# A change to a kernel

A Trainium2 kernel in raw Bass for eight cores. Each change is traced through the code before it is run; then its result is given, and at the end why.

## The inputs

From the reference program:

~~~python
D_MODEL = 1024
BATCH = 8
SEQ = 2048
DEPTH = 2
N_META = 16
BLOCK = 128
META_PAD = BLOCK - N_META
HEAD_DIM = 64
ROPE_THETA = 10000.0
NORM_EPS = 1e-6
NEG_INF = -1e30
SWA_HEADS = D_MODEL // (2 * HEAD_DIM)
SWA_KV_HEADS = SWA_HEADS // 4
SWA_GROUP = SWA_HEADS // SWA_KV_HEADS
SWA_WINDOW = 128
SWA_WIDTH = SWA_HEADS * HEAD_DIM
SWA_KV_WIDTH = SWA_KV_HEADS * HEAD_DIM
CONV_CHANNELS = D_MODEL // 2
CONV_WIDTH = 31
CONV_LN_EPS = 1e-5
SB_HEADS = D_MODEL // HEAD_DIM
SB_WIDTH = SB_HEADS * HEAD_DIM
AB_SPLITS = (SWA_WIDTH, SWA_KV_WIDTH, SWA_KV_WIDTH, SWA_WIDTH, 2 * CONV_CHANNELS, CONV_CHANNELS)
AB_IN = sum(AB_SPLITS)
AB_MIX = SWA_WIDTH + CONV_CHANNELS
SB_SPLITS = (SB_WIDTH, SB_WIDTH, SB_WIDTH, SB_WIDTH)
SB_IN = sum(SB_SPLITS)
N_EVEN = (DEPTH + 1) // 2
N_ODD = DEPTH // 2
def setup_inputs(seed: int = 0) -> dict:
    key = jax.random.key(seed)
    ks = jax.random.split(key, 16)
    f32 = jnp.float32
    nrm = lambda k, s: jax.random.normal(k, s, dtype=f32)
    return {
        "x": nrm(ks[0], (BATCH, SEQ, D_MODEL)),
        "meta_tokens": nrm(ks[1], (N_META, D_MODEL)),
        "ab_pre_norm": 1.0 + 0.05 * nrm(ks[2], (N_EVEN, D_MODEL)),
        "ab_w_in": nrm(ks[3], (N_EVEN, D_MODEL, AB_IN)) * D_MODEL ** -0.5,
        "ab_sinks": nrm(ks[4], (N_EVEN, SWA_HEADS)),
        "ab_conv_w": nrm(ks[5], (N_EVEN, CONV_WIDTH, CONV_CHANNELS)) * CONV_WIDTH ** -0.5,
        "ab_conv_b": 0.02 * nrm(ks[6], (N_EVEN, CONV_CHANNELS)),
        "ab_conv_ln_g": 1.0 + 0.05 * nrm(ks[7], (N_EVEN, CONV_CHANNELS)),
        "ab_conv_ln_b": 0.02 * nrm(ks[8], (N_EVEN, CONV_CHANNELS)),
        "ab_w_pw2": nrm(ks[9], (N_EVEN, CONV_CHANNELS, CONV_CHANNELS)) * CONV_CHANNELS ** -0.5,
        "ab_w_out": nrm(ks[10], (N_EVEN, AB_MIX, D_MODEL)) * AB_MIX ** -0.5,
        "ab_post_norm": 1.0 + 0.05 * nrm(ks[11], (N_EVEN, D_MODEL)),
        "sb_pre_norm": 1.0 + 0.05 * nrm(ks[12], (N_ODD, D_MODEL)),
        "sb_w_in": nrm(ks[13], (N_ODD, D_MODEL, SB_IN)) * D_MODEL ** -0.5,
        "sb_w_out": nrm(ks[14], (N_ODD, SB_WIDTH, D_MODEL)) * SB_WIDTH ** -0.5,
        "sb_post_norm": 1.0 + 0.05 * nrm(ks[15], (N_ODD, D_MODEL)),
    }
~~~

## The kernel

This version passes the check below. Parts that the changes do not touch are left out, as marked.

~~~python
import numpy as np
from contextlib import ExitStack
import concourse.bass as bass
import concourse.mybir as mybir
from concourse.bass_utils import run_bass_kernel_spmd
F32 = mybir.dt.float32
BF16 = mybir.dt.bfloat16
AF = mybir.ActivationFunctionType
ALU = mybir.AluOpType
D = 1024
T = 2176
NB = 17
PAD = 112
SEQ = 2048
NEG = -240000.0
NEG_SB = -30000.0
W0C = 27 * 128
NT = 256
EPS = 1e-6
# ... lines 20 to 36 stand in the diff
NROWS = 1024 + 8
class Engine:
    def __init__(self, e):
        self.e = e
        self.seen = {}
    def wait_ge(self, sem, value):
        if value > self.seen.get(sem.name, 0):
            self.seen[sem.name] = value
            self.e.wait_ge(sem, value)
class Arena:
# ... lines 47 to 50 left out
    def f32(self, n):
        assert self.off + n <= self.n, ('SBUF arena overflow', self.off, n, self.n)
        a = self.ap[:, self.off:self.off + n]
        self.off += n
        return a
    def bf16(self, n):
        w = (n + 1) // 2
        return self.f32(w).bitcast(BF16)
    def mark(self):
        return self.off
    def reset(self, m):
        self.off = m
CHUNKS = [(b0, min(2, NB - b0)) for b0 in range(0, NB, 2)]
# ... lines 64 to 81 stand in the diff
    w0_d = dt('w0', [D, W0C])
    wpw2_d = dt('wpw2', [512, 512])
    wout0_d = dt('wout0', [D, D])
    w1_d = dt('w1', [8, D, 512])
    wout1_d = dt('wout1', [D, D])
    vecs_d = dt('vecs', [128, NVEC])
    rows_d = dt('rows', [128, NROW])
    cst_d = dt('cst', [128, NCD])
# ... lines 90 to 96 stand in the diff
        def sem(name):
            return st.enter_context(nc.semaphore(name))
        def bank(i):
            return ps[:, i * 512:(i + 1) * 512]
        def bankbf(i):
            return ps[:, i * 512:(i + 1) * 512].bitcast(BF16)
        h = A.f32(NB * D).rearrange('p (b d) -> p b d', b=NB)
        cst = A.bf16(NCB)
        vecs = A.f32(NVEC)
        rows = A.f32(NROWS)
        stat = A.f32(3 * 2 * NB)
# ... lines 108 to 111 left out
        ident = cst[:, K_ID:K_ID + 128]
        tri = cst[:, K_TRI:K_TRI + 128]
        comp = cst[:, K_COMP:K_COMP + 128]
# ... lines 115 to 134 left out
        pT = [A.bf16(512) for _ in range(3)]
# ... lines 136 to 138 left out
        ptmp = A.f32(512)
        sig = ropeA
        cs = A.f32(2 * NT).rearrange('p (k n) -> p k n', k=2)
# ... lines 142 to 164 stand in the diff
        d_cst, d_cstm, d_vecs, d_sink, d_rows = sem('d_cst'), sem('d_cstm'), sem('d_vecs'), sem('d_sink'), sem('d_rows')
        d_h = [sem('d_h%d' % b) for b in range(NB)]
        d_w0, d_wpw2, d_wout0, d_cs, d_w1, d_wout1, d_out = (sem('d_w0'), sem('d_wpw2'), sem('d_wout0'), sem('d_cs'),
                                                             sem('d_w1'), sem('d_wout1'), sem('d_out'))
        s_h0, s_ones, s_halo, s_esink = sem('s_h0'), sem('s_ones'), sem('s_halo'), sem('s_esink')
        s_nact, s_rs, s_xs, s_xT, s_xn = sem('s_nact'), sem('s_rs'), sem('s_xs'), sem('s_xT'), sem('s_xn')
        s_rot = sem('s_rot')
        s_rope, s_radd = sem('s_rope'), sem('s_radd')
        s_ga, s_v, s_sig, s_u, s_gb = sem('s_ga'), sem('s_v'), sem('s_sig'), sem('s_u'), sem('s_gb')
        s_sc, s_p, s_av, s_den, s_atok = sem('s_sc'), sem('s_p'), sem('s_av'), sem('s_den'), sem('s_atok')
        s_aT, s_mixa = sem('s_aT'), sem('s_mixa')
        s_dg, s_cv, s_acc, s_y, s_stat = sem('s_dg'), sem('s_cv'), sem('s_acc'), sem('s_y'), sem('s_stat')
        s_mean, s_var, s_rstd, s_z, s_cact, s_mixc = (sem('s_mean'), sem('s_var'), sem('s_rstd'), sem('s_z'),
                                                      sem('s_cact'), sem('s_mixc'))
# ... lines 179 to 187 stand in the diff
            e.dma_start(out=rows[:, RS_SINK:RS_SINK + 8], in_=rows_d[:, R_SINK:R_SINK + 8]).then_inc(d_sink, 16)
            sp_.wait_ge(s_h0, 1)
            e.dma_start(out=h[PAD:128, 0, :], in_=meta_d).then_inc(d_h[0], 16)
            for b in range(1, NB):
                e.dma_start(out=h[:, b, :], in_=x_d[(b - 1) * 128:b * 128, :]).then_inc(d_h[b], 16)
            e.dma_start(out=rows[:, 0:1024], in_=rows_d[:, R_GPOST0:R_GPOST0 + 1024]).then_inc(d_rows, 16)
            for ch, (b0, nb) in enumerate(CHUNKS):
                sp_.wait_ge(s_rope, 5 * ch)
                e.dma_start(out=cs[:, :, 0:nb * 128], in_=rope3[:, :, b0 * 128:(b0 + nb) * 128]).then_inc(d_cs, 16)
            sp_.wait_ge(s_oe, 2 * NB)
            e.dma_start(out=rows[:, 0:1024], in_=rows_d[:, R_GPOST1:R_GPOST1 + 1024]).then_inc(d_rows, 16)
            for b in range(1, NB):
                sp_.wait_ge(s_hadd, 2 * NB + 2 * b)
                e.dma_start(out=out_d[(b - 1) * 128:b * 128, :], in_=h[:, b, :]).then_inc(d_out, 16)
            sp_.wait_ge(d_out, 16 * (NB - 1))
# ... lines 203 to 209 stand in the diff
                e.dma_start(out=wpw2[:, kc, :], in_=wpw2_d[kc * 128:(kc + 1) * 128, :]).then_inc(d_wpw2, 16)
            for kc in range(8):
                e.dma_start(out=wout0[:, kc, :], in_=wout0_d[kc * 128:(kc + 1) * 128, :]).then_inc(d_wout0, 16)
            e.memset(ubuf[:, :, 0:30], 0.0).then_inc(s_halo, 4)
            e.memset(vext[:, :, :, 64:66], 1.0).then_inc(s_ones, 1)
            for ch, (b0, nb) in enumerate(CHUNKS):
                t0, nt = b0 * 128, nb * 128
                for i in range(5):
                    po.wait_ge(s_rope, 5 * ch + i + 1)
                    if i < 4:
                        po.wait_ge(s_sc, SC0[b0])
                        e.tensor_tensor(out=qT[:, i, 0:nt], in0=ropeA[:, 0:nt], in1=ropeB[:, 0:nt],
                                        op=ALU.add).then_inc(s_radd, 1)
                    else:
                        e.tensor_tensor(out=kT[:, t0:t0 + nt], in0=ropeA[:, 0:nt], in1=ropeB[:, 0:nt],
                                        op=ALU.add).then_inc(s_radd, 1)
                for i in range(4):
                    po.wait_ge(s_cv, 8 * (4 * ch + 4))
                    po.wait_ge(s_u, 4 * ch + i + 1)
                    e.tensor_copy(out=ubuf[:, i, 0:30], in_=ubuf[:, i, nt:nt + 30]).then_inc(s_halo, 1)
                for b in range(b0, b0 + nb):
                    for half in range(2):
                        po.wait_ge(s_oe, 2 * b + half + 1)
# ... lines 233 to 246 stand in the diff
                    hs = h[:, b, half * 512:(half + 1) * 512]
                    e.tensor_tensor(out=hs, in0=hs, in1=ptmp1[:, 0:512], op=ALU.add).then_inc(s_hadd, 1)
        def pe_program(e):
# ... lines 250 to 256 left out
            def norm_transposes(n, src, uses0):
                pe.wait_ge(s_xs, n + 1)
                pe.wait_ge(uses0[0], uses0[1])
                for kc in range(8):
                    m = e.transpose(out=bankbf(0)[:, kc * 128:(kc + 1) * 128], in_=src[:, kc * 128:(kc + 1) * 128], identity=ident)
                m.then_inc(s_xT, 1)
# ... lines 263 to 265 left out
            for ch, (b0, nb) in enumerate(CHUNKS):
                nt = nb * 128
# ... lines 268 to 274 left out
                for i in range(5):
                    bk = rotate()
# ... lines 277 to 280 left out
                for i in range(0, 4, 2):
                    bk = rotate()
# ... lines 283 to 285 left out
                for bi in range(nb):
                    bk = rotate()
# ... lines 288 to 292 left out
                def side_job(k):
                    bk = rotate()
# ... lines 295 to 298 left out
                    else:
                        i = 2 * (k - 4)
                        proj(bk, 0, C_GB + i)
                        proj(bk, 256, C_GB + i + 1).then_inc(s_rot, 1)
                        freed.append((s_gb, 4 * ch + i + 2))
                side = 0
                for bi in range(nb):
                    n = b0 + bi
                    kbs = [n] + ([n - 1] if n >= 2 else []) + ([0] if n >= 1 else [])
                    mcols = [K_MCUR0 if n == 0 else K_MCUR] + ([K_MPREV] if n >= 2 else []) + ([K_MMETA] if n >= 1 else [])
                    for g in range(2):
                        rhs_q = qT[g * 64:(g + 1) * 64, :, bi * 128:(bi + 1) * 128]
                        pe.wait_ge(s_radd, 5 * (ch + 1))
                        pe.wait_ge(d_cstm, 16)
                        sc = SC0[n] + g * len(kbs)
                        for ti, kb in enumerate(kbs):
                            pe.wait_ge(s_p, sc)
                            if bi == 0 and g == 0:
# ... lines 317 to 323 stand in the diff
                            if side < 6:
                                side_job(side)
                                side += 1
                        ob = bank(7)[:, 0:260].rearrange('p (i d) -> p i d', i=4)
# ... lines 328 to 331 left out
                        for i in range(4):
                            for ti, kb in enumerate(kbs):
                                m = e.matmul(out=ob[:, i, :], lhsT=pT[ti][:, i * 128:(i + 1) * 128], rhs=vext[:, kb, g, 0:65],
# ... lines 335 to 337 left out
                    pe.wait_ge(s_xn, b0 + nb)
# ... lines 339 to 345 left out
                for i in range(4):
                    bk = rotate()
# ... lines 348 to 369 left out
                for oc in range(4):
                    bk = rotate()
# ... lines 372 to 384 left out
                for bi in range(nb):
                    for half in range(2):
                        for c in range(8):
                            m = e.matmul(out=bank([(5, 6), (4, 7)][bi][half]), lhsT=mixT[:, c, bi * 128:(bi + 1) * 128],
                                         rhs=wout0[:, c, half * 512:(half + 1) * 512], start=c == 0, stop=c == 7)
# ... lines 390 to 496 stand in the diff
                        m = e.matmul(out=bank(u % 4), lhsT=mixT1[:, c, (b - 1) * 128:b * 128],
                                     rhs=wout1[:, c, half * 512:(half + 1) * 512], start=c == 0, stop=c == 7)
                    m.then_inc(s_op, 1)
        def act_program(e):
            ac = Engine(e)
            def norm_stats(n, src, junk_, d):
                sq, lg, rs = stat[:, n:n + 1], stat[:, 34 + n:35 + n], stat[:, 68 + n:69 + n]
                ac.wait_ge(d[0], d[1])
                e.activation(out=junk_, in_=src, func=AF.Square, accum_out=sq).then_inc(s_nact, 1)
                ac.wait_ge(s_nact, 2 * n + 1)
                e.activation(out=lg, in_=sq, func=AF.Ln, scale=1.0 / D, bias=EPS).then_inc(s_nact, 1)
                ac.wait_ge(s_nact, 2 * n + 2)
                e.activation(out=rs, in_=lg, func=AF.Exp, scale=-0.5).then_inc(s_rs, 1)
            def out_stats(n, banks, junk_):
                for half in range(2):
                    ac.wait_ge(s_op, 2 * n + half + 1)
# ... lines 513 to 522 left out
            for ch, (b0, nb) in enumerate(CHUNKS):
                nt = nb * 128
# ... lines 525 to 536 left out
                def side_job(k):
                    bk = [1, 2, 3][(ROT0[ch] + 7 + nb + k) % 3]
# ... lines 539 to 564 left out
                for i in range(4):
# ... lines 566 to 568 left out
                    bk = [1, 2, 3][(ROT0[ch] + 13 + nb + i) % 3]
                    ac.wait_ge(s_cv, 8 * (4 * ch + i + 1))
                    e.activation(out=acc[:, i, 0:nt], in_=bank(bk)[:, 0:nt], func=AF.Identity,
                                 bias=vecs[:, V_CB + i:V_CB + i + 1]).then_inc(s_acc, 1)
                    ac.wait_ge(s_acc, 4 * ch + i + 1)
                    ac.wait_ge(s_stat, 4 * ch)
                    e.activation(out=ybf[:, i, 0:nt], in_=acc[:, i, 0:nt], func=AF.Copy).then_inc(s_y, 1)
                    e.activation(out=ysq[:, i, 0:nt], in_=acc[:, i, 0:nt], func=AF.Square).then_inc(s_y, 1)
                ac.wait_ge(s_stat, 4 * ch + 4)
                ac.wait_ge(s_z, 4 * ch)
                e.activation(out=mean_sb[:, 0:nt], in_=bank(4)[:, 0:nt], func=AF.Copy).then_inc(s_mean, 1)
                ac.wait_ge(s_var, ch + 1)
                e.activation(out=var_sb[:, 0:nt], in_=var_sb[:, 0:nt], func=AF.Ln, bias=1e-5).then_inc(s_lnv, 1)
                ac.wait_ge(s_lnv, ch + 1)
                e.activation(out=var_sb[:, 0:nt], in_=var_sb[:, 0:nt], func=AF.Exp, scale=-0.5).then_inc(s_rstd, 1)
                for i in range(4):
                    ac.wait_ge(s_z, 4 * ch + i + 1)
                    ac.wait_ge(s_mixc, 4 * ch)
                    e.activation(out=cact[:, i, 0:nt], in_=acc[:, i, 0:nt], func=AF.Silu, scale=vecs[:, V_LNG + i:V_LNG + i + 1],
                                 bias=vecs[:, V_LNB + i:V_LNB + i + 1]).then_inc(s_cact, 1)
                for bi in range(nb):
                    out_stats(b0 + bi, [(5, 6), (4, 7)][bi], junk)
# ... lines 591 to 629 stand in the diff
            dv = Engine(e)
            def scale_block(n, src, dst):
                dv.wait_ge(s_rs, n + 1)
                dv.wait_ge(s_xT, n)
                e.tensor_scalar(out=dst, in0=src, scalar1=stat[:, 68 + n:69 + n], scalar2=None, op0=ALU.mult).then_inc(s_xs, 1)
            def gain_block(n, gcol, dst):
                dv.wait_ge(s_xT, n + 1)
                dv.wait_ge(d_vecs, 16)
                e.tensor_tensor(out=dst, in0=bankbf(0).rearrange('p (k n) -> p k n', k=8),
                                in1=vecs[:, gcol:gcol + 8].unsqueeze(2).to_broadcast([128, 8, 128]), op=ALU.mult).then_inc(s_xn, 1)
            def out_block(n, b, banks, ptmp_):
                dv.wait_ge(s_osq, 2 * n + 2)
                e.tensor_tensor(out=osum[:, n:n + 1], in0=ostat[:, 2 * n:2 * n + 1], in1=ostat[:, 2 * n + 1:2 * n + 2],
                                op=ALU.add).then_inc(s_oss, 1)
                dv.wait_ge(s_orstd, n + 1)
                dv.wait_ge(d_rows, 16 if n < NB else 32)
# ... lines 646 to 653 left out
            for ch, (b0, nb) in enumerate(CHUNKS):
                nt = nb * 128
# ... lines 656 to 699 left out
                for i in range(4):
# ... lines 701 to 705 left out
                    for q in range(8):
# ... lines 707 to 712 left out
                        e.tensor_tensor(out=dg_all[:, (grp % 2) * 512:(grp % 2) * 512 + kk * 128].rearrange('p (k m) -> p k m', k=kk),
                                        in0=ident.unsqueeze(1).to_broadcast([128, kk, 128]),
                                        in1=vecs[:, w:w + kk].unsqueeze(2).to_broadcast([128, kk, 128]), op=ALU.mult).then_inc(s_dg, 1)
                dv.wait_ge(s_mean, ch + 1)
                e.tensor_tensor(out=var_sb[:, 0:nt], in0=mean_sb[:, 0:nt], in1=mean_sb[:, 0:nt], op=ALU.mult).then_inc(s_msq, 1)
                dv.wait_ge(s_msq, ch + 1)
                e.tensor_tensor(out=var_sb[:, 0:nt], in0=bank(5)[:, 0:nt], in1=var_sb[:, 0:nt], op=ALU.subtract).then_inc(s_var, 1)
                for i in range(4):
                    dv.wait_ge(s_y, 8 * ch + 8)
                    e.tensor_tensor(out=acc[:, i, 0:nt], in0=acc[:, i, 0:nt], in1=mean_sb[:, 0:nt], op=ALU.subtract).then_inc(s_zc, 1)
                    dv.wait_ge(s_zc, 4 * ch + i + 1)
                    dv.wait_ge(s_rstd, ch + 1)
                    e.tensor_tensor(out=acc[:, i, 0:nt], in0=acc[:, i, 0:nt], in1=var_sb[:, 0:nt], op=ALU.mult).then_inc(s_z, 1)
                for oc in range(4):
                    dv.wait_ge(s_rot, r0 + 13 + nb + oc + 1)
                    dv.wait_ge(s_gb, 4 * ch + oc + 1)
                    e.tensor_tensor(out=mixT[:, 4 + oc, 0:nt], in0=rbank(17 + nb + oc)[:, 0:nt], in1=gbT[:, oc, 0:nt],
                                    op=ALU.mult).then_inc(s_mixc, 1)
# ... lines 731 to 781 stand in the diff
            block.tensor(pe_program)
            block.scalar(act_program)
            block.vector(dve_program)
# ... lines 785 to 787 left out
def _consts():
    c = np.zeros((128, NCD), np.float32)
    K_SBM, K_MCUR, K_MPREV, K_MMETA, K_MCUR0 = D_L1M, D_L0M, D_L0M + 512, D_L0M + 1024, D_L0M + 1536
    r = np.arange(128)
    c[:, K_ID:K_ID + 128] = np.eye(128, dtype=np.float32)
# ... lines 793 to 802 stand in the diff
    c[:, K_MPREV:K_MPREV + 512] = np.tile(prev, (1, 4))
    mm = np.zeros((128, 512), np.float32)
    mm[:PAD, :] = NEG
    c[:, K_MMETA:K_MMETA + 512] = mm
    cur0 = cur.copy()
    cur0[:PAD, :] = NEG
    c[:, K_MCUR0:K_MCUR0 + 512] = np.tile(cur0, (1, 4))
    return c
def _rope_tables():
    p = np.arange(128)
# ... lines 813 to 831 left out
    return np.ascontiguousarray(np.concatenate([qperm, qs, k, ks, ga, glu, gb, v], axis=1).astype(np.float32))
# ... lines 833 to 839 left out
def _fm(vec, nchunk):
    return np.ascontiguousarray(np.asarray(vec, np.float32).reshape(nchunk, 128).T)
_NC_CACHE = {}
def kernel(x, meta_tokens, ab_pre_norm, ab_w_in, ab_sinks, ab_conv_w, ab_conv_b, ab_conv_ln_g, ab_conv_ln_b, ab_w_pw2,
           ab_w_out, ab_post_norm, sb_pre_norm, sb_w_in, sb_w_out, sb_post_norm):
    f = lambda a: np.ascontiguousarray(np.asarray(a, dtype=np.float32))
    x = f(x)
    vecs = np.zeros((128, NVEC), np.float32)
    vecs[:, V_GPRE0:V_GPRE0 + 8] = _fm(f(ab_pre_norm)[0], 8)
    vecs[:, V_GPRE1:V_GPRE1 + 8] = _fm(f(sb_pre_norm)[0], 8)
    cw = f(ab_conv_w)[0]
    vecs[:, V_CW:V_CW + 124] = cw.T.reshape(4, 128, 31).transpose(1, 0, 2).reshape(128, 124)
# ... lines 852 to 857 stand in the diff
    rows[:, R_SINK:R_SINK + 8] = f(ab_sinks)[0][None, :]
    shared = {
        'meta': f(meta_tokens), 'w0': _layout_w0(f(ab_w_in)[0]), 'wpw2': f(ab_w_pw2)[0], 'wout0': f(ab_w_out)[0],
        'w1': _layout_w1(f(sb_w_in)[0]), 'wout1': f(sb_w_out)[0], 'vecs': vecs, 'rows': rows, 'cst': _consts(),
# ... lines 862 to 869 left out
~~~

## The check

Each version is built for the chip and then run in the instruction-level simulator with its race detector on. The run must end, and the outputs must be finite and agree with the reference within bounds. A version can fail by a data race, a semaphore race, a deadlock, NaN or inf, wrong values, a read of memory that it has not written, or a refusal by the build. The simulator fills memory that was never written with NaN and refuses most reads of bytes that still belong to an earlier tile. The race detector takes semaphore waits and drains, with what follows from them, as order. Queue order serves between TensorE's matmuls and transposes, except in the row-tile case below; on another engine it does not order a compute instruction's write after an earlier compute instruction's read, whatever the distance. It also counts as data races, when nothing orders them, two engines on one PSUM bank and 32-partition quadrant, reads included; two matmuls from different row tiles of one tiling mode into one bank and quadrant; and two Pool instructions in which different Q7 cores both read or both write the same 16 partitions, the cores being counted from each operand's start partition. A wait on an engine's compute instruction covers its earlier compute instructions. Most reads of SBUF or PSUM bytes last written under another tensor's name are refused, padding included.

## Change 1, to the kernel above

~~~diff
--- before.py
+++ after.py
@@ -20,17 +20,18 @@
 C_Q, C_QS, C_K, C_KS, C_GA, C_GLA, C_GLB, C_GB, C_V = 0, 4, 8, 9, 10, 14, 18, 22, 26
 K_ID, K_TRI, K_COMP, K_ONES = 0, 128, 256, 384
 K_MASK = 512
-K_MCUR = K_MASK
+K_MCUR = 0
 K_MPREV = K_MCUR + 512
 K_MMETA = K_MPREV + 512
 K_MCUR0 = K_MMETA + 512
 K_SBM = K_MASK
-NCB = K_MASK + 5 * 512
+NCB = K_MASK + 512
 D_L0M = 512
 D_L1M = 512 + 2048
-NCD = 512 + 2048 + 2560
+NCD = 512 + 2048 + 512
 V_GPRE0, V_GPRE1, V_CW, V_CB, V_LNG, V_LNB = 0, 8, 16, 16 + 124, 16 + 128, 16 + 132
-NVEC = 16 + 136
+V_META = 16 + 136
+NVEC = 16 + 137
 R_GPOST0, R_GPOST1, R_SINK = 0, 1024, 2048
 NROW = 2048 + 8
 RS_GPOST, RS_SINK = 0, 1024
@@ -64,18 +65,21 @@
 ROT0 = [sum(21 + nb for _, nb in CHUNKS[:c]) for c in range(len(CHUNKS) + 1)]
 NTILE = [1, 2] + [3] * 15
 SC0 = [2 * sum(NTILE[:n]) for n in range(NB + 1)]
-TILES = [(j, kb) for j in range(4) for kb in range(4 * j + 4, -1, -1)]
-NTL = len(TILES)
-QK_GROUPS = [(w, t0, min(256, T - t0)) for w in (0, 1) for t0 in range(0, T, 256)]
-GROUPS = QK_GROUPS + [(3, b * 128, 128) for b in range(NB)] + [(2, t0, 256) for t0 in range(128, T, 256)]
+STEPS = [(j, m) for j in range(8) for m in range(j + 1, -1, -1)]
+NS = len(STEPS)
+CARRY = [sum(1 for _, m in STEPS[:i] if m > 0) for i in range(NS + 1)]
+GROUPS = ([('g', n) for n in range(4)] + [('q', n) for n in range(4)] + [('k', n) for n in range(5)]
+          + [('v', m) for m in range(9)])
 NG = len(GROUPS)
+UNITS = [(k, hf) for k, (kind, n) in enumerate(GROUPS) for hf in ((0, 1) if kind in 'gq' or (kind == 'k' and n < 4) else (2,))]
+UNIT0 = 6
 def col0(i):
-    j, kb = TILES[i]
-    return max(0, kb - (4 * j + 1)) * 128
-def fills(i):
-    return i >= 3 and col0(i) == 0 and (i + 1 >= NTL or col0(i + 1) == 0)
+    j, m = STEPS[i]
+    return 128 if m == j + 1 else 0
+def carried(g):
+    return CARRY[NS] * (g // NS) + CARRY[g % NS]
 def build():
-    nc = bass.Bass('TRN2', target_bir_lowering=False)
+    nc = bass.Bass('TRN2', target_bir_lowering=False, dynamic_dma_scratch_size=8192)
     dt = lambda name, shape, kind='ExternalInput': nc.dram_tensor(name, shape, F32, kind=kind).ap()
     x_d = dt('x', [SEQ, D])
     meta_d = dt('meta', [16, D])
@@ -90,7 +94,7 @@
     rope_d = dt('rope', [128, 2 * T])
     out_d = dt('out', [SEQ, D], kind='ExternalOutput')
     with ExitStack() as st:
-        NW = 53200
+        NW = 55200
         arena_t = st.enter_context(nc.sbuf_tensor('arena', [128, NW], F32))
         ps = st.enter_context(nc.psum_tensor('ps', [128, 4096], F32))
         A = Arena(arena_t, NW)
@@ -142,23 +146,27 @@
         xs = A.bf16(D)
         junk = A.bf16(D)
         den = A.f32(8)
+        cstm = A.bf16(2048)
         A.reset(base_mark)
         xn_flat = A.bf16(8 * T)
         xnT1 = xn_flat.rearrange('p (k n) -> p k n', k=8)
         wout1 = xn_flat[:, 0:8 * D].rearrange('p (k n) -> p k n', k=8)
         mixT1 = A.bf16(8 * SEQ).rearrange('p (k n) -> p k n', k=8)
-        qT1s = [A.bf16(T) for _ in range(2)]
-        kT1s = [A.bf16(T) for _ in range(2)]
-        gT1s = [A.bf16(SEQ) for _ in range(2)]
-        v1s = [A.bf16(NB * 128).rearrange('p (b d) -> p b d', b=NB) for _ in range(2)]
+        qT1s = [A.bf16(SEQ) for _ in range(2)]
+        kT1s = [A.bf16(9 * 256).rearrange('p (m r k) -> p m r k', m=9, r=2) for _ in range(2)]
+        v1s = [A.bf16(9 * 256).rearrange('p (m r d) -> p m r d', m=9, r=2) for _ in range(2)]
+        graw = A.f32(SEQ)
+        gT1 = A.bf16(SEQ)
         w1b = A.bf16(8 * 512).rearrange('p (k n) -> p k n', k=8)
         tm = A.mark()
-        e_sb = [[A.f32(512) for _ in range(2)] for _ in range(2)]
-        eP = [A.f32(512) for _ in range(2)]
-        sp = [[A.bf16(512) for _ in range(2)] for _ in range(2)]
-        a_sb = [[A.bf16(512) for _ in range(2)] for _ in range(2)]
+        e_sb = [A.f32(1024).rearrange('p (s r q) -> p s r q', s=2, r=2) for _ in range(4)]
+        sx = [A.f32(512).rearrange('p (s q) -> p s q', s=2) for _ in range(2)]
+        sp = [A.bf16(512).rearrange('p (s q) -> p s q', s=2) for _ in range(2)]
+        a_sb = [A.bf16(1024).rearrange('p (s r q) -> p s r q', s=2, r=2) for _ in range(3)]
+        if A.mark() > NW:
+            raise ValueError('SBUF')
         A.reset(tm)
-        xs1 = A.bf16(D)
+        xs1 = [A.bf16(D) for _ in range(2)]
         junk1 = A.bf16(D)
         ptmp1 = A.f32(512)
         rope3 = rope_d.rearrange('p (k n) -> p k n', k=2)
@@ -179,9 +187,11 @@
         s_op, s_osq, s_oss, s_orstd, s_oe, s_hadd = (sem('s_op'), sem('s_osq'), sem('s_oss'), sem('s_orstd'),
                                                      sem('s_oe'), sem('s_hadd'))
         s_lnv, s_msq, s_zc, s_oln = sem('s_lnv'), sem('s_msq'), sem('s_zc'), sem('s_oln')
-        s_pj, s_pv, s_pg = sem('s_pj'), sem('s_pv'), sem('s_pg')
-        s_z1, s_e, s_sp, s_P, s_eP, s_a, s_o, s_mix = (sem('s_z1'), sem('s_e'), sem('s_sp'), sem('s_P'), sem('s_eP'),
-                                                       sem('s_a'), sem('s_o'), sem('s_mix'))
+        s_pj, s_ev, s_gate = sem('s_pj'), sem('s_ev'), sem('s_gate')
+        s_pad = sem('s_pad')
+        s_z1, s_e, s_t, s_s, s_sp, s_P, s_cy, s_X, s_a, s_o, s_mix = (
+            sem('s_z1'), sem('s_e'), sem('s_t'), sem('s_s'), sem('s_sp'), sem('s_P'), sem('s_cy'), sem('s_X'), sem('s_a'),
+            sem('s_o'), sem('s_mix'))
         def sync_program(e):
             sp_ = Engine(e)
             e.dma_start(out=vecs, in_=vecs_d).then_inc(d_vecs, 16)
@@ -203,7 +213,7 @@
         def pool_program(e):
             po = Engine(e)
             e.dma_start(out=cst[:, 0:512], in_=cst_d[:, 0:512]).then_inc(d_cst, 16)
-            e.dma_start(out=cst[:, K_MASK:K_MASK + 2048], in_=cst_d[:, D_L0M:D_L0M + 2048]).then_inc(d_cstm, 16)
+            e.dma_start(out=cstm, in_=cst_d[:, D_L0M:D_L0M + 2048]).then_inc(d_cstm, 16)
             for kc in range(8):
                 e.dma_start(out=w0[:, kc, :], in_=w0_d[kc * 128:(kc + 1) * 128, :]).then_inc(d_w0, 16)
             for kc in range(4):
@@ -233,14 +243,30 @@
                         hs = h[:, b, half * 512:(half + 1) * 512]
                         e.tensor_tensor(out=hs, in0=hs, in1=ptmp[:, 0:512], op=ALU.add).then_inc(s_hadd, 1)
             po.wait_ge(s_hadd, 2 * NB)
-            e.dma_start(out=cst[:, K_MASK:K_MASK + 640], in_=cst_d[:, D_L1M:D_L1M + 640]).then_inc(d_cstm, 16)
-            for c in range(8):
+            e.dma_start(out=cst[:, K_MASK:K_MASK + 512], in_=cst_d[:, D_L1M:D_L1M + 512]).then_inc(d_cstm, 16)
+            for st_ in range(2):
+                e.memset(kT1s[st_][:, 8, :, 64:128], 0.0).then_inc(s_pad, 1)
+                e.memset(v1s[st_][:, 8, :, :], 0.0).then_inc(s_pad, 1)
+            def load_w1(c):
                 po.wait_ge(s_pj, NG * c)
                 for kc in range(8):
                     e.dma_start(out=w1b[:, kc, :], in_=w1_d[c, kc * 128:(kc + 1) * 128, :]).then_inc(d_w1, 16)
-            po.wait_ge(s_pj, NG * 8)
-            for kc in range(8):
-                e.dma_start(out=wout1[:, kc, :], in_=wout1_d[kc * 128:(kc + 1) * 128, :]).then_inc(d_wout1, 16)
+            def pair_sum(g):
+                c0 = col0(g % NS)
+                po.wait_ge(s_t, g + 1)
+                po.wait_ge(s_sp, g - 1)
+                e.tensor_tensor(out=sx[g % 2][:, :, c0:256], in0=e_sb[g % 4][:, :, 0, c0:256], in1=e_sb[g % 4][:, :, 1, c0:256],
+                                op=ALU.add).then_inc(s_s, 1)
+            load_w1(0)
+            load_w1(1)
+            for g in range(8 * NS):
+                pair_sum(g)
+                if g % NS == UNIT0 + len(UNITS) and g // NS < 6:
+                    load_w1(g // NS + 2)
+                if g == 6 * NS + UNIT0 + len(UNITS):
+                    po.wait_ge(s_pj, NG * 8)
+                    for kc in range(8):
+                        e.dma_start(out=wout1[:, kc, :], in_=wout1_d[kc * 128:(kc + 1) * 128, :]).then_inc(d_wout1, 16)
             for b in range(1, NB):
                 for half in range(2):
                     po.wait_ge(s_oe, 2 * (NB + b - 1) + half + 1)
@@ -317,7 +343,7 @@
                                 pe.wait_ge(s_oe, 2 * b0)
                             m = e.matmul(out=bank(4 + ti), lhsT=kT[g * 64:(g + 1) * 64, kb * 128:(kb + 1) * 128], rhs=rhs_q,
                                          start=True, stop=False)
-                            m = e.matmul(out=bank(4 + ti), lhsT=ident, rhs=cst[:, mcols[ti]:mcols[ti] + 512], start=False,
+                            m = e.matmul(out=bank(4 + ti), lhsT=ident, rhs=cstm[:, mcols[ti]:mcols[ti] + 512], start=False,
                                          stop=True)
                             m.then_inc(s_sc, 1)
                         for _ in range(2 if 2 * bi + g < 2 else 1):
@@ -390,107 +416,106 @@
                         m.then_inc(s_op, 1)
             pe.wait_ge(s_hadd, 2 * NB)
             for b in range(NB):
-                norm_transposes(NB + b, xs1, (s_xn, NB + b))
-            def proj_group(c, k, bk, free):
-                which, t0, nt = GROUPS[k]
-                st_ = c % 2
+                pe.wait_ge(s_xs, NB + b + 1)
+                pe.wait_ge(s_xn, NB + b - 1)
+                for kc in range(8):
+                    m_ = e.transpose(out=bankbf(b % 2)[:, kc * 128:(kc + 1) * 128], in_=xs1[b % 2][:, kc * 128:(kc + 1) * 128],
+                                     identity=ident)
+                m_.then_inc(s_xT, 1)
+            def project(c, u, bk, behind):
+                k, hf = UNITS[u]
+                kind, n = GROUPS[k]
                 pe.wait_ge(d_w1, 128 * (c + 1))
+                if hf != 1:
+                    pe.wait_ge(s_ev, NG * c + k + 1 - behind)
+                if kind == 'v':
+                    nk = 128 if n < 8 else 64
+                    pe.wait_ge(s_xn, NB + min(2 * n + 2, NB))
+                    for r in range(2):
+                        for kc in range(8):
+                            m_ = e.matmul(out=bank(bk)[0:nk, r * 128:(r + 1) * 128],
+                                          lhsT=xnT1[:, kc, 256 * n + r:256 * n + 2 * nk:2], rhs=w1b[:, kc, 256:384],
+                                          start=kc == 0, stop=kc == 7)
+                    m_.then_inc(s_pj, 1)
+                    return
+                col, t0, nt = {'q': (0, 128 + 512 * n, 512), 'k': (128, 512 * n, 512 if n < 4 else 128), 'g': (384, 128 + 512 * n, 512)}[kind]
                 pe.wait_ge(s_xn, NB + (t0 + nt) // 128)
-                pe.wait_ge(free[0], free[1])
-                for kc in range(8):
-                    if which < 3:
-                        col = [0, 128, 384][which]
-                        m = e.matmul(out=bank(bk)[:, 0:nt], lhsT=w1b[:, kc, col:col + 128], rhs=xnT1[:, kc, t0:t0 + nt],
-                                     start=kc == 0, stop=kc == 7)
-                    else:
-                        m = e.matmul(out=bank(bk)[:, 0:128], lhsT=xnT1[:, kc, t0:t0 + 128], rhs=w1b[:, kc, 256:384],
-                                     start=kc == 0, stop=kc == 7)
-                m.then_inc(s_pj, 1)
-            def read_of(c, k):
-                return (s_pg, 8 * c + k - 35 + 1) if GROUPS[k][0] == 2 else (s_pv, 35 * c + k + 1)
-            ZB = [[0, 1], [2, 3]]
-            for k in range(NG):
-                proj_group(0, k, k % 4, read_of(0, k - 4) if k >= 4 else (s_xn, 2 * NB))
-            last7 = (s_oe, 2 * NB)
-            for c in range(8):
-                st_ = c % 2
-                qT1, kT1, v1 = qT1s[st_], kT1s[st_], v1s[st_]
-                i0 = c * NTL
-                nfill = 0
-                def scores(s, i):
-                    j, kb = TILES[i]
-                    zb, c0, q0 = ZB[s][i % 2], col0(i), (4 * j + 1) * 128
-                    d = kb - (4 * j + 1)
-                    pe.wait_ge(s_e, 2 * (i0 + i - 2) + s + 1)
-                    m = e.matmul(out=bank(zb)[:, c0:512], lhsT=kT1[s * 64:(s + 1) * 64, kb * 128:(kb + 1) * 128],
-                                 rhs=qT1[s * 64:(s + 1) * 64, q0 + c0:q0 + 512], start=True, stop=not (d >= 0 or kb == 0))
-                    if d >= 0:
-                        m = e.matmul(out=bank(zb)[:, c0:c0 + 128], lhsT=ident, rhs=cst[:, K_SBM:K_SBM + 128], start=False, stop=True)
-                    elif kb == 0:
-                        m = e.matmul(out=bank(zb), lhsT=ident, rhs=cst[:, K_SBM + 128:K_SBM + 640], start=False, stop=True)
-                    m.then_inc(s_z1, 1)
-                def warm():
-                    pe.wait_ge(last7[0], last7[1])
-                    e.matmul(out=bank(7), lhsT=tri, rhs=cst[:, K_SBM + 128:K_SBM + 640], start=True, stop=True)
-                def weighted(s, i):
-                    j, kb = TILES[i]
-                    c0 = col0(i)
-                    pe.wait_ge(s_a, 2 * (i0 + i) + s + 1)
-                    if kb == 4 * j + 4:
-                        pe.wait_ge(s_mix, 4 * c + j)
-                    e.matmul(out=bank(6)[s * 64:(s + 1) * 64, c0:512], lhsT=v1[:, kb, s * 64:(s + 1) * 64],
-                             rhs=a_sb[s][i % 2][:, c0:512], start=kb == 4 * j + 4, stop=kb == 0,
-                             skip_group_check=True).then_inc(s_o, 1)
-                pe.wait_ge(s_pv, 35 * (c + 1))
-                pe.wait_ge(s_pg, 8 * (c + 1))
-                pe.wait_ge(d_cstm, 32)
-                scores(0, 0)
-                scores(1, 0)
-                filled = False
-                for i in range(NTL):
-                    j, kb = TILES[i]
-                    c0 = col0(i)
-                    if kb < 4 * j + 4:
-                        cp = col0(i - 1)
-                        for s in range(2):
-                            pe.wait_ge(s_eP, 2 * (i0 + i - 1) + s + 1)
-                            e.matmul(out=bank(4 + s)[:, cp:512], lhsT=comp, rhs=sp[s][(i - 1) % 2][:, cp:512], start=False,
-                                     stop=False, skip_group_check=True)
-                    if i + 1 < NTL:
-                        scores(0, i + 1)
-                        scores(1, i + 1)
-                    if not filled:
-                        warm()
+                for kc in [range(0, 4), range(4, 8), range(8)][hf]:
+                    m_ = e.matmul(out=bank(bk)[:, 0:nt], lhsT=w1b[:, kc, col:col + 128], rhs=xnT1[:, kc, t0:t0 + nt],
+                                  start=kc == 0, stop=kc == 7)
+                if hf != 0:
+                    m_.then_inc(s_pj, 1)
+            def scores(g):
+                c, i = g // NS, g % NS
+                j, m = STEPS[i]
+                c0 = col0(i)
+                pe.wait_ge(s_ev, NG * (c + 1))
+                pe.wait_ge(s_e, g - 1)
+                for r in range(2):
                     for s in range(2):
-                        pe.wait_ge(s_sp, 2 * (i0 + i) + s + 1)
-                        if kb == 4 * j + 4:
-                            pe.wait_ge(s_eP, 2 * (i0 + i - 1) + s + 1)
-                        e.matmul(out=bank(4 + s)[:, c0:512], lhsT=tri, rhs=sp[s][i % 2][:, c0:512], start=kb == 4 * j + 4,
-                                 stop=False, skip_group_check=True).then_inc(s_P, 1)
-                    if i >= 1:
-                        weighted(0, i - 1)
-                        weighted(1, i - 1)
-                    filled = c < 7 and nfill < NG and fills(i)
-                    if filled:
-                        proj_group(c + 1, nfill, 7, last7)
-                        last7 = read_of(c + 1, nfill)
-                        nfill += 1
-                    else:
-                        warm()
-                weighted(0, NTL - 1)
-                weighted(1, NTL - 1)
-                first = nfill
-                while c < 7 and nfill < NG:
-                    pe.wait_ge(s_e, 2 * (i0 + NTL))
-                    t = nfill - first
-                    proj_group(c + 1, nfill, t % 4, read_of(c + 1, nfill - 4) if t >= 4 else (s_e, 2 * (i0 + NTL)))
-                    nfill += 1
+                        m_ = e.matmul(out=bank(2 * (g % 2) + s)[:, 256 * r + c0:256 * r + 256],
+                                      lhsT=kT1s[c % 2][s * 64:(s + 1) * 64, m, r, :],
+                                      rhs=qT1s[c % 2][s * 64:(s + 1) * 64, 256 * j + c0:256 * j + 256],
+                                      start=r == 0, stop=r == 1 and m < j, skip_group_check=True)
+                if m >= j:
+                    mk = K_SBM + 256 * (m - j)
+                    for s in range(2):
+                        m_ = e.matmul(out=bank(2 * (g % 2) + s).rearrange('p (r q) -> p r q', r=2)[:, :, c0:c0 + 128], lhsT=ident,
+                                      rhs=cst[:, mk:mk + 256].rearrange('p (r q) -> p r q', r=2), start=False, stop=True,
+                                      skip_group_check=True)
+                m_.then_inc(s_z1, 1)
+            Pb = bank(4).rearrange('p (s q) -> p s q', s=2)
+            def sums(g):
+                i = g % NS
+                j, m = STEPS[i]
+                c0 = col0(i)
+                pe.wait_ge(s_sp, g + 1)
+                if m == j + 1:
+                    pe.wait_ge(s_X, g)
+                e.matmul(out=Pb[:, :, c0:256], lhsT=tri, rhs=sp[g % 2][:, :, c0:256], start=m == j + 1, stop=m == 0,
+                         skip_group_check=True).then_inc(s_P, 1)
+            def carry(g):
+                i = g % NS
+                c0 = col0(i)
+                if STEPS[i][1] > 0:
+                    pe.wait_ge(s_X, g + 1)
+                    e.matmul(out=Pb[:, :, c0:256], lhsT=comp, rhs=sp[g % 2][:, :, c0:256], start=False, stop=False,
+                             skip_group_check=True).then_inc(s_cy, 1)
+            def weighted(g):
+                c, i = g // NS, g % NS
+                j, m = STEPS[i]
+                c0 = col0(i)
+                pe.wait_ge(s_a, g + 1)
+                if m == j + 1:
+                    pe.wait_ge(s_mix, 8 * c + j)
+                for r in range(2):
+                    for s in range(2):
+                        m_ = e.matmul(out=bank(6)[s * 64:(s + 1) * 64, c0:256], lhsT=v1s[c % 2][:, m, r, s * 64:(s + 1) * 64],
+                                      rhs=a_sb[g % 3][:, s, r, c0:256], start=m == j + 1 and r == 0, stop=m == 0 and r == 1,
+                                      skip_group_check=True)
+                m_.then_inc(s_o, 1)
+            for u in range(len(UNITS)):
+                project(0, u, 2 + UNITS[u][0] % 4, 4)
+            pe.wait_ge(d_cstm, 32)
+            pe.wait_ge(s_pad, 4)
+            for g in range(3):
+                scores(g)
+            for g in range(8 * NS):
+                c, i = g // NS, g % NS
+                sums(g)
+                if g + 3 < 8 * NS:
+                    scores(g + 3)
+                if c < 7 and 0 <= i - UNIT0 < len(UNITS):
+                    project(c + 1, i - UNIT0, 7, 1)
+                if g >= 1:
+                    weighted(g - 1)
+                carry(g)
+            weighted(8 * NS - 1)
             pe.wait_ge(d_wout1, 128)
             for b in range(1, NB):
                 for half in range(2):
                     u = 2 * (b - 1) + half
-                    pe.wait_ge(s_mix, 32)
-                    pe.wait_ge(s_e, 2 * 8 * NTL)
+                    pe.wait_ge(s_mix, 64)
                     if u >= 4:
                         pe.wait_ge(s_oe, 2 * NB + u - 3)
                     for c in range(8):
@@ -591,39 +616,40 @@
             ac.wait_ge(s_hadd, 2 * NB)
             for b in range(NB):
                 norm_stats(NB + b, h[:, b, :], junk1, (s_hadd, 2 * b + 2))
-            def gate(c, k, bk):
-                which, t0, nt = GROUPS[k]
-                if which == 2:
-                    ac.wait_ge(s_pj, NG * c + k + 1)
-                    ac.wait_ge(s_mix, 4 * (c - 1))
-                    e.activation(out=gT1s[c % 2][:, t0 - 128:t0 - 128 + nt], in_=bank(bk)[:, 0:nt], func=AF.Silu).then_inc(s_pg, 1)
-            ZB = [[0, 1], [2, 3]]
-            for k in range(NG):
-                gate(0, k, k % 4)
-            for c in range(8):
-                i0 = c * NTL
-                nfill = 0
-                for i in range(NTL):
-                    c0 = col0(i)
-                    for s in range(2):
-                        ac.wait_ge(s_z1, 2 * (i0 + i) + s + 1)
-                        ac.wait_ge(s_a, 2 * (i0 + i - 2) + s + 1)
-                        e.activation(out=e_sb[s][i % 2][:, c0:512], in_=bank(ZB[s][i % 2])[:, c0:512], func=AF.Exp).then_inc(s_e, 1)
-                    for s in range(2):
-                        ac.wait_ge(s_e, 2 * (i0 + i) + s + 1)
-                        ac.wait_ge(s_P, 2 * (i0 + i - 1) + s + 1)
-                        e.activation(out=sp[s][i % 2][:, c0:512], in_=e_sb[s][i % 2][:, c0:512], func=AF.Ln, bias=1.0).then_inc(s_sp, 1)
-                    if c < 7 and nfill < NG and fills(i):
-                        gate(c + 1, nfill, 7)
-                        nfill += 1
-                    for s in range(2):
-                        ac.wait_ge(s_P, 2 * (i0 + i) + s + 1)
-                        ac.wait_ge(s_a, 2 * (i0 + i - 1) + s + 1)
-                        e.activation(out=eP[s][:, c0:512], in_=bank(4 + s)[:, c0:512], func=AF.Exp, scale=-1.0).then_inc(s_eP, 1)
-                first = nfill
-                while c < 7 and nfill < NG:
-                    gate(c + 1, nfill, (nfill - first) % 4)
-                    nfill += 1
+            def gates(c):
+                ac.wait_ge(s_ev, NG * c + 4)
+                ac.wait_ge(s_mix, 8 * c)
+                e.activation(out=gT1, in_=graw, func=AF.Silu).then_inc(s_gate, 1)
+            def expo(g):
+                i = g % NS
+                c0 = col0(i)
+                ac.wait_ge(s_z1, g + 1)
+                ac.wait_ge(s_a, g - 3)
+                zs = ps[:, 1024 * (g % 2):1024 * (g % 2) + 1024].rearrange('p (s r q) -> p s r q', s=2, r=2)
+                bias = vecs[:, V_META:V_META + 1] if STEPS[i][1] == 0 else 0.0
+                e.activation(out=e_sb[g % 4][:, :, :, c0:256], in_=zs[:, :, :, c0:256], func=AF.Exp, bias=bias).then_inc(s_e, 1)
+            def logs(g):
+                c0 = col0(g % NS)
+                ac.wait_ge(s_s, g + 1)
+                ac.wait_ge(s_P, g - 1)
+                ac.wait_ge(s_cy, carried(g - 1) if g >= 1 else 0)
+                e.activation(out=sp[g % 2][:, :, c0:256], in_=sx[g % 2][:, :, c0:256], func=AF.Ln, bias=1.0).then_inc(s_sp, 1)
+            def expo_sums(g):
+                c0 = col0(g % NS)
+                ac.wait_ge(s_P, g + 1)
+                ac.wait_ge(s_a, g)
+                e.activation(out=bank(5).rearrange('p (s q) -> p s q', s=2)[:, :, c0:256],
+                             in_=bank(4).rearrange('p (s q) -> p s q', s=2)[:, :, c0:256], func=AF.Exp, scale=-1.0).then_inc(s_X, 1)
+            gates(0)
+            expo(0)
+            expo(1)
+            for g in range(8 * NS):
+                logs(g)
+                if g + 2 < 8 * NS:
+                    expo(g + 2)
+                expo_sums(g)
+                if g % NS == 0 and g > 0:
+                    gates(g // NS)
             for b in range(1, NB):
                 out_stats(NB + b - 1, (0, 1) if b % 2 else (2, 3), junk1)
         def dve_program(e):
@@ -731,51 +757,71 @@
                 for bi in range(nb):
                     out_block(b0 + bi, b0 + bi, [(5, 6), (4, 7)][bi], ptmp)
             dv.wait_ge(s_hadd, 2 * NB)
+            def gain_block1(b):
+                dv.wait_ge(s_xT, NB + b + 1)
+                e.tensor_tensor(out=xnT1[:, :, b * 128:(b + 1) * 128], in0=bankbf(b % 2).rearrange('p (k n) -> p k n', k=8),
+                                in1=vecs[:, V_GPRE1:V_GPRE1 + 8].unsqueeze(2).to_broadcast([128, 8, 128]),
+                                op=ALU.mult).then_inc(s_xn, 1)
             for b in range(NB):
-                scale_block(NB + b, h[:, b, :], xs1)
-                gain_block(NB + b, V_GPRE1, xnT1[:, :, b * 128:(b + 1) * 128])
+                dv.wait_ge(s_rs, NB + b + 1)
+                dv.wait_ge(s_xT, NB + b - 1)
+                e.tensor_scalar(out=xs1[b % 2], in0=h[:, b, :], scalar1=stat[:, 68 + NB + b:69 + NB + b], scalar2=None,
+                                op0=ALU.mult).then_inc(s_xs, 1)
+                if b >= 1:
+                    gain_block1(b - 1)
+            gain_block1(NB - 1)
             def evict(c, k, bk):
-                which, t0, nt = GROUPS[k]
+                kind, n = GROUPS[k]
                 st_ = c % 2
-                if which == 2:
-                    return
                 dv.wait_ge(s_pj, NG * c + k + 1)
-                dv.wait_ge(s_o, 2 * NTL * (c - 1))
-                if which == 0:
-                    e.tensor_scalar(out=qT1s[st_][:, t0:t0 + nt], in0=bank(bk)[:, 0:nt], scalar1=0.125, scalar2=None,
-                                    op0=ALU.mult).then_inc(s_pv, 1)
-                elif which == 1:
-                    e.tensor_copy(out=kT1s[st_][:, t0:t0 + nt], in_=bank(bk)[:, 0:nt]).then_inc(s_pv, 1)
+                dv.wait_ge(s_o, NS * (c - 1))
+                if kind == 'g':
+                    dv.wait_ge(s_gate, c)
+                    m_ = e.tensor_copy(out=graw[:, 512 * n:512 * n + 512], in_=bank(bk))
+                elif kind == 'q':
+                    m_ = e.tensor_scalar(out=qT1s[st_][:, 512 * n:512 * n + 512], in0=bank(bk), scalar1=0.125, scalar2=None, op0=ALU.mult)
+                elif kind == 'k' and n < 4:
+                    m_ = e.tensor_copy(out=kT1s[st_][:, 2 * n:2 * n + 2, :, :], in_=bank(bk).rearrange('p (m k r) -> p m r k', m=2, r=2))
+                elif kind == 'k':
+                    m_ = e.tensor_copy(out=kT1s[st_][:, 8, :, 0:64], in_=bank(bk)[:, 0:128].rearrange('p (k r) -> p r k', r=2))
                 else:
-                    e.tensor_copy(out=v1s[st_][:, t0 // 128, :], in_=bank(bk)[:, 0:128]).then_inc(s_pv, 1)
-            def gated(c, i):
-                j = TILES[i][0]
-                q0 = 512 * j
-                dv.wait_ge(s_o, 2 * (c * NTL + i) + 2)
-                dv.wait_ge(s_pg, 8 * (c + 1))
-                e.tensor_tensor(out=mixT1[:, c, q0:q0 + 512], in0=bank(6), in1=gT1s[c % 2][:, q0:q0 + 512], op=ALU.mult).then_inc(s_mix, 1)
+                    nk = 128 if n < 8 else 64
+                    dv.wait_ge(s_pad, 4)
+                    m_ = e.tensor_copy(out=v1s[st_][0:nk, n, :, :], in_=bank(bk)[0:nk, 0:256].rearrange('p (r d) -> p r d', r=2))
+                m_.then_inc(s_ev, 1)
+            def product(g):
+                c0 = col0(g % NS)
+                dv.wait_ge(s_e, g + 1)
+                eb = e_sb[g % 4]
+                e.scalar_tensor_tensor(out=eb[:, :, 1, c0:256], in0=eb[:, :, 0, c0:256], scalar=1.0, in1=eb[:, :, 1, c0:256],
+                                       op0=ALU.add, op1=ALU.mult).then_inc(s_t, 1)
+            def weights(g):
+                c0 = col0(g % NS)
+                dv.wait_ge(s_t, g + 1)
+                dv.wait_ge(s_X, g + 1)
+                dv.wait_ge(s_o, g - 2)
+                X = bank(5).rearrange('p (s q) -> p s q', s=2)[:, :, c0:256]
+                e.tensor_tensor(out=a_sb[g % 3][:, :, :, c0:256], in0=e_sb[g % 4][:, :, :, c0:256],
+                                in1=X.unsqueeze(2).to_broadcast([128, 2, 2, 256 - c0]), op=ALU.mult).then_inc(s_a, 1)
+            def gated(c, j):
+                dv.wait_ge(s_o, NS * c + STEPS.index((j, 0)) + 1)
+                dv.wait_ge(s_gate, c + 1)
+                e.tensor_tensor(out=mixT1[:, c, 256 * j:256 * j + 256], in0=bank(6)[:, 0:256], in1=gT1[:, 256 * j:256 * j + 256],
+                                op=ALU.mult).then_inc(s_mix, 1)
             for k in range(NG):
-                evict(0, k, k % 4)
-            for c in range(8):
-                i0 = c * NTL
-                nfill = 0
-                for i in range(NTL):
-                    c0 = col0(i)
-                    if i >= 1 and TILES[i - 1][1] == 0:
-                        gated(c, i - 1)
-                    if c < 7 and nfill < NG and fills(i):
-                        evict(c + 1, nfill, 7)
-                        nfill += 1
-                    for s in range(2):
-                        dv.wait_ge(s_eP, 2 * (i0 + i) + s + 1)
-                        dv.wait_ge(s_o, 2 * (i0 + i - 2) + s + 1)
-                        e.tensor_tensor(out=a_sb[s][i % 2][:, c0:512], in0=e_sb[s][i % 2][:, c0:512], in1=eP[s][:, c0:512],
-                                        op=ALU.mult).then_inc(s_a, 1)
-                gated(c, NTL - 1)
-                first = nfill
-                while c < 7 and nfill < NG:
-                    evict(c + 1, nfill, (nfill - first) % 4)
-                    nfill += 1
+                evict(0, k, 2 + k % 4)
+            product(0)
+            product(1)
+            for g in range(8 * NS):
+                c, i = g // NS, g % NS
+                if g + 2 < 8 * NS:
+                    product(g + 2)
+                if g >= 1 and STEPS[(g - 1) % NS][1] == 0:
+                    gated((g - 1) // NS, STEPS[(g - 1) % NS][0])
+                weights(g)
+                if c < 7 and 0 <= i - UNIT0 < len(UNITS) and UNITS[i - UNIT0][1] != 0:
+                    evict(c + 1, UNITS[i - UNIT0][0], 7)
+            gated(7, 7)
             for b in range(1, NB):
                 out_block(NB + b - 1, b, (0, 1) if b % 2 else (2, 3), ptmp1)
         with nc.Block() as block:
@@ -793,10 +839,10 @@
     c[:, K_TRI:K_TRI + 128] = (r[:, None] >= r[None, :]).astype(np.float32)
     c[:, K_COMP:K_COMP + 128] = (r[:, None] < r[None, :]).astype(np.float32)
     c[:, K_ONES:K_ONES + 128] = 1.0 / 512.0
-    c[:, K_SBM:K_SBM + 128] = np.where(r[:, None] < r[None, :], 0.0, NEG_SB)
-    mp = np.zeros((128, 512), np.float32)
-    mp[:PAD, :] = NEG_SB
-    c[:, K_SBM + 128:K_SBM + 640] = mp
+    for par in range(2):
+        key = 2 * r[:, None] + par
+        c[:, K_SBM + par * 128:K_SBM + par * 128 + 128] = np.where(key < 128 + r[None, :], 0.0, NEG_SB)
+        c[:, K_SBM + 256 + par * 128:K_SBM + 256 + par * 128 + 128] = np.where(key < r[None, :], 0.0, NEG_SB)
     cur = np.where(r[:, None] <= r[None, :], 0.0, NEG).astype(np.float32)
     prev = np.where(r[:, None] > r[None, :], 0.0, NEG).astype(np.float32)
     c[:, K_MCUR:K_MCUR + 512] = np.tile(cur, (1, 4))
@@ -852,6 +898,7 @@
     vecs[:, V_CB:V_CB + 4] = _fm(f(ab_conv_b)[0], 4)
     vecs[:, V_LNG:V_LNG + 4] = _fm(f(ab_conv_ln_g)[0], 4)
     vecs[:, V_LNB:V_LNB + 4] = _fm(f(ab_conv_ln_b)[0], 4)
+    vecs[:PAD // 2, V_META] = NEG_SB
     rows = np.zeros((128, NROW), np.float32)
     rows[:, R_GPOST0:R_GPOST0 + D] = f(ab_post_norm)[0][None, :]
     rows[:, R_GPOST1:R_GPOST1 + D] = f(sb_post_norm)[0][None, :]
~~~

### Trace

1. Hunks in order.
   - Constants: masks are re-cut, `NCB` becomes 1024, `NCD` 3072, and vecs gains column `V_META`=152.
   - Schedule: `STEPS` (256 keys per step, by parity), `GROUPS`, `UNITS`, `carried`; the DMA scratch becomes 8192.
   - Buffers: `NW` 55200; `cstm`; layer-1 q/k/v layouts, `graw`, `gT1`, `e_sb`×4, `sx`, `sp`, `a_sb`×3, `xs1`×2.
   - Semaphores: `s_ev`, `s_gate`, `s_pad`, `s_t`, `s_s`, `s_cy`, `s_X`.
   - Pool: layer-0 masks go to `cstm`; pad memsets, `load_w1`, `pair_sum`.
   - PE: layer-0 mask source, two-bank transposes, `project`, `scores`, `sums`, `carry`, `weighted`.
   - ACT: `gates`, `expo`, `logs`, `expo_sums`.
   - DVE: `gain_block1`, `evict`, `product`, `weights`, `gated`.
   - Host: parity masks and `V_META`.

2. Counts. `NS` = 2+3+...+9 = 44, so 352 steps. `NG` = 4+4+5+9 = 22. `UNITS` = 8+8+9+9 = 34, run at i = 6..39. `project` raises `s_pj` once per group: half 0 raises nothing.

3. Is the algebra right? `product` leaves e1' = (1+e0)·e1; `pair_sum` gives e0+e1', and 1 plus that is (1+e0)(1+e1). `logs` takes its Ln. `tri` sums pairs k' >= k, and X = exp(-P). The even key's weight is e0·X and the odd key's e1·(1+e0)·X, which are the stick-breaking weights. `comp` then completes each column to the full pair total. The order m = j+1 down to 0 goes from newest keys to oldest.

4. Masks. Queries start at 128+256j. For m=j the condition is key < 128+q, masked on columns 0..127; later columns see all 256 keys. For m=j+1 with c0=128 it is key < q'. Both match `_consts`, which ends at 2560+512 = 3072. Pad keys 0..111 are pair rows 0..55, `PAD // 2` = 56, applied as the Exp bias at m=0. At m=8 local keys 128 and up are always masked. Their kT and v bytes are zeroed under `s_pad`; PE waits `s_pad` 4, and `evict` of v does too. No NaN enters.

5. PSUM bits. In `scores`, r=0 starts and clears the bank; r=1 without start meets clear bits and overwrites; the mask then adds. The two s halves are different row tiles but use different banks. In bank 4 the m=j+1 step starts on columns 128..255 of both s; at m=j columns 0..127 have clear bits and overwrite, the others add. Bank 6 does the same, each s clearing its own two quadrants. The Trainium skill's PSUM page states this clearing over bank and written quadrants, data kept. In v projections r=1 starts again in the same bank, but r=0 has finished accumulating, so its data stands.

6. Can engines meet in a bank? Banks 0-3: `scores(g)` waits `s_e` g-1, so `expo(g-2)` has read. Bank 4: `sums(g)` follows `carry(g-1)`, which waited `s_X` g; where no carry ran, m==j+1 waits `s_X` g itself. ACT waits `s_P` g+1. Bank 5: ACT writes after `s_a` g, DVE reads after `s_X` g+1. Bank 6: the opening `weighted` waits `s_mix` 8c+j. Bank 7: units with `hf != 1` wait for the preceding group's `s_ev`. Initial projections use banks 2-5 with `s_ev` k-3, and scores wait for all 22. Transposes wait `s_xn` NB+b-1, the gain of b-2. All ordered.

7. SBUF reuse.
   - `e_sb[g%4]`: `expo(g)` waits `s_a` g-3, which is `weights(g-4)`; that implies its pair sum through s_s, sp, P and X.
   - `sx`: `pair_sum` waits `s_sp` g-1.
   - `sp`: `logs` waits `s_P` g-1 and `carried(g-1)`, the carries of steps 0..g-2.
   - `a_sb`: waits `s_o` g-2, so `weighted(g-3)` is done.
   - `graw`: `evict` for head c waits `s_gate` c. `gT1`: `gates` waits `s_mix` 8c.
   - q/k/v sets: `s_o` 44(c-1) frees the set of head c-2.
   - `xs1`/`junk1` under `e_sb[0]`, `e_sb[1]`: `expo` waits `s_z1`, after the transposes. At the end `ptmp1` and `junk1` follow `s_mix` 64 through `s_op`.
   - `wout1` over xnT1: `s_pj` 176, every projection done.

8. Deadlock, first trip. Pool stops at `load_w1(1)` for `s_pj` 22; the first projections need the weights that `load_w1(0)` has already issued and DVE's gains and evictions, and `s_pad` is raised before the loads. `scores(2)` needs `expo(0)`, which follows `gates(0)` at `s_ev` 4. Then product(0), pair_sum(0), logs(0), sums(0), expo_sums(0), weights(0) follow; product(2) needs expo(2), placed after logs(0). No cycle.

9. Middle trip g=39,40. `load_w1(2)` after pair_sum(40) waits `s_pj` 44, raised in PE iteration 39. That iteration needs logs(39), expo(40) and DVE's eviction of iteration 38, none of which needs pair_sum(41). At i=41, `scores(g+3)` enters the next head and needs `s_ev` 44, given at DVE iteration 39. At g=44 `gates(1)` waits `s_mix` 8; DVE's gated(0,7) follows product(46), whose expo(46) precedes `gates` on ACT, and weighted(43) is in PE iteration 44. The last trip drops the prefetches under `g + 3 < 8 * NS` and its siblings, and ends with weighted(351) and `gated(7, 7)`; PE then waits 64. Closed.

10. Legality. `weights` and `expo` use three free dims; `weights` has one PSUM input. ACT writes bank 5 in fp32. Pool touches only SBUF, every operand from partition 0, so its Q7 shares match. The stride-2 slice to 256n+2·nk gives 128 columns, or 64 for n=8. The k eviction splits 512 as 2·128·2.

11. Space. 55200·4 = 220800 bytes plus 8192 scratch = 228992, under 229376 by 384; the old layout left 192. In the arena: h 17408, cst 512, vecs 153, rows 1032, stat 102 make 19207. Layer 1 to `tm`: 8704+8192+2048+2304+2304+2048+1024+2048 = 28672. After it: 4096+1024+512+1536 = 7168. The total is 55047, leaving 153 words for the allocations in lines 108 to 111, which are not printed. ostat 68, osum 34 and a 34-word rstd would make 136 and fit; a fourth 34-word array would not. This stays open. Whether the halved scratch suffices for Pool's DMAs is also not shown; each moves at most 128 rows at a time.

12. Weighing. No race, cycle or wrong index was found. The riskiest new access is ACT's write of bank 5 against DVE's read, closed by `ac.wait_ge(s_a, g)` and `dv.wait_ge(s_X, g + 1)`. The remaining doubt is the tight arena, which would show as a build refusal. The forecast is a pass.

Verdict before the run: it passes the check (chance of passing: 80 in 100).

### Result

The version passed the check. It also gave the right result on a Trainium2 chip.

## Why change 1 passed

A near version failed with a data race:

~~~text
PsumBankConflict: PSUM bank conflict (core 0): DVE READ(ps) and the earlier PE WRITE(ps) both use PSUM bank 0, partitions 0-31, and nothing orders them: the earlier instruction is PE instruction #4531 and engine DVE is only synchronized with PE instructions through #4528.
Prior Instruction I-5327 :  PE Matmult out=[dt.float32@ps_set:[[4096, 128], [1, 512]]] in=[dt.bfloat16@arena_set+43174:[[110400, 128], [1, 512]], dt.bfloat16@arena_set+93350:[[110400, 128], [1, 128]]] start_tensor_calc=False stop_tensor_calc=False tile_size=(128, 128) tile_position=(0, 0) 
[cut]
~~~

From that version to this one:

~~~diff
--- before.py
+++ after.py
@@ -496,5 +496,5 @@
                 m_.then_inc(s_o, 1)
             for u in range(len(UNITS)):
-                project(0, u, UNITS[u][0] % 4, 4)
+                project(0, u, 2 + UNITS[u][0] % 4, 4)
             pe.wait_ge(d_cstm, 32)
             pe.wait_ge(s_pad, 4)
@@ -810,5 +810,5 @@
                                 op=ALU.mult).then_inc(s_mix, 1)
             for k in range(NG):
-                evict(0, k, k % 4)
+                evict(0, k, 2 + k % 4)
             product(0)
             product(1)
~~~

The tightest place is the handover from the layer-1 norm to the first projections. Transposes alternate banks 0 and 1 (`bankbf(b % 2)`). The last, b=16, waits `s_xn` NB+15, so gains 0 to 14 are done; DVE may still owe the reads of gain 15 (bank 1) and gain 16 (bank 0). The first unit, a gate group, waits for its weights (`d_w1`) and, of the gains, only for `s_xn` NB+5, which PE has already passed; its `s_ev` target is -3, which is no wait.

`project(0, u, 2 + UNITS[u][0] % 4, 4)`, with `evict(0, k, 2 + k % 4)`, puts these groups in banks 2 to 5. Banks 0 and 1 are next written by `scores`, after `s_ev` 22; those evictions follow both gains on DVE.

The near version used `UNITS[u][0] % 4`, so group 0 wrote bank 0. Its PE #4531 fits that unit at kc=2: bank 0, 512 columns, and operands 50176 elements apart, as the layout gives for t0=128 and col=384. The matmuls kc=0 to 2 are then #4529 to #4531, so #4528 is the last transpose, and the one DVE read of bank 0 that waits for it is `gain_block1(16)`.

The rule, from the message and the skill's PSUM page: two engines on one bank and quadrant need an order, reads included.

The trace in hindsight. The forecast was right. Step 6 came nearest: it has the transposes waiting for "the gain of b-2" and the "Initial projections use banks 2-5". It did not join them: gains 15 and 16 may be pending when projection starts, so the choice of banks, not a wait, is the protection.

Step 11 rested on left-out lines and guessed array sizes. The build settles that the arena fits. The near message's operand offset places `xn_flat` at word 19347, so unprinted allocations take 140 of the 153 words and 13 remain. The passing run and the run on the chip also settle that the halved scratch served in this case.

To carry over. When a change alternates PSUM banks between two stages, list which reads of the old stage may still be pending at the new stage's first write. Check that a wait or a different bank separates each of them.
